# A change to a kernel

A Trainium2 kernel in raw Bass. Each change is traced through the code before it is run; then its result is given, and at the end why.

## The inputs

From the reference program:

~~~python
D_MODEL = 1024
BATCH = 1
SEQ = 1024
DEPTH = 1
MEM_LEN = 256
RW_HEADS = 8
RW_HEAD_DIM = 64
RW_WIDTH = RW_HEADS * RW_HEAD_DIM
DECAY_LORA = 64
AAA_LORA = 64
GATE_LORA = 128
RW_COLS = 3 * RW_WIDTH + DECAY_LORA + AAA_LORA + GATE_LORA
GN_EPS = 64e-5
ML_HEADS = 4
ML_HEAD_DIM = 128
ML_WIDTH = ML_HEADS * ML_HEAD_DIM
ML_CONV = 4
ML_CHUNK = 64
ML_COLS = 4 * ML_WIDTH + 2 * ML_HEADS
ML_NORM_EPS = 1e-6
IN_COLS = RW_COLS + ML_COLS + 2 * D_MODEL
D_FF = 2816
FFN_HALF = 0.5
XA_HEADS = 4
XA_HEAD_DIM = D_MODEL // XA_HEADS
NORM_EPS = 1e-5
kernel_name = "hybrid_rwkv7_mlstm_macaron_memxattn"
~~~

The reference program's inputs, by name, type and shape:

~~~text
x: float32 [1, 1024, 1024]
mem: float32 [1, 256, 1024]
ffn1_norm: float32 [1, 1024]
ffn1_w_gate: float32 [1, 1024, 2816]
ffn1_w_up: float32 [1, 1024, 2816]
ffn1_w_down: float32 [1, 2816, 1024]
mix_norm: float32 [1, 1024]
w_in: float32 [1, 1024, 5896]
rw_mu: float32 [1, 1792]
rw_w0: float32 [1, 512]
rw_w2: float32 [1, 64, 512]
rw_a0: float32 [1, 512]
rw_a2: float32 [1, 64, 512]
rw_g2: float32 [1, 128, 512]
rw_k_k: float32 [1, 512]
rw_k_a: float32 [1, 512]
rw_r_k: float32 [1, 8, 64]
rw_gn_w: float32 [1, 512]
rw_gn_b: float32 [1, 512]
ml_conv_w: float32 [1, 4, 1024]
ml_conv_b: float32 [1, 1024]
ml_i_b: float32 [1, 4]
ml_f_b: float32 [1, 4]
ml_norm: float32 [1, 512]
w_up_rw: float32 [1, 512, 1024]
w_up_ml: float32 [1, 512, 1024]
w_out: float32 [1, 1024, 1024]
xa_norm: float32 [1, 1024]
mem_norm: float32 [1, 1024]
xa_wq: float32 [1, 1024, 1024]
xa_wkv: float32 [1, 1024, 2048]
xa_wo: float32 [1, 1024, 1024]
ffn2_norm: float32 [1, 1024]
ffn2_w_gate: float32 [1, 1024, 2816]
ffn2_w_up: float32 [1, 1024, 2816]
ffn2_w_down: float32 [1, 2816, 1024]
final_norm: float32 [1024]
~~~

## The kernel

This version passes the check below. Parts that the changes do not touch are left out, as marked.

~~~python
from contextlib import ExitStack, nullcontext
import numpy as np
import concourse.bass as bass
from concourse import mybir
P = 128
D = 1024
T = 1024
KD = D // P
HALF = 512
NHALF = T // HALF
MEM = 256
FF = 2816
FFC = FF // P
FF_PARTS = (8, 8, 6)
SEG = 128
NSEG = T // SEG
NH = 8
HD = 64
RC = 4
MH = 4
XH = 4
RW_UNITS = 14
ML_UNITS = 16
LEVELS = 7
DEC = SEG + 1
# ... lines 26 to 53 left out
class Steps:
    def __init__(self, sem, names):
        self.sem, self.names, self.n = sem, names, len(names)
        self.where = {name: k + 1 for k, name in enumerate(names)}
        self.next = 0
        assert len(self.where) == self.n
    def sig(self, name):
        assert self.names[self.next % self.n] == name, (name, self.names[self.next % self.n])
        self.next += 1
        return self.sem, 1
    def at(self, name, it):
        return self.sem, (it + 1) * self.n + self.where[name]
L_PE, L_ACT, L_POOL = ["lora"], ["th", "ad", "tw", "ta", "gt"], ["kkr", "sq"]
# ... lines 67 to 82 left out
B_POOL = ["bvb", "ysq", "y2", "y3", "y4"]
M_PE = ["kT", "vT", "S", "num", "dC", "yT"]
# ... lines 85 to 92 stand in the diff
    sems = {}
    def sem(name):
        if name not in sems:
            sems[name] = ctx.enter_context(nc.semaphore(name))
        return sems[name]
    def dram(name, shape):
        return nc.dram_tensor(name, shape, F32, kind="Internal").ap()
    x_park = dram("x_park", [P, KD, T])
    zrw_d = dram("zrw_d", [RW_UNITS, P, T])
# ... lines 102 to 108 stand in the diff
    end = nc.sbuf_usable_end
    top = {}
    def place(group, after, name, shape, dt=F32):
        at = top.get(group, top[after] if after else base)
        size = int(np.prod(shape[1:])) * 4
        top[group] = at + (size + 63) // 64 * 64
        assert top[group] <= end, (group, name, top[group] - end)
        return nc.alloc_sbuf_tensor_at(name, shape, dt, offset=at)
# ... lines 117 to 120 left out
    zero = nc.alloc_sbuf_tensor_at("zero", [P, 1], F32, offset=top["small"] - 32)
    mx = nc.alloc_sbuf_tensor_at("mx", [P, 4 * XH], F32, offset=top["small"] - 128)
    raw = place("common", "small", "raw", [P, 2, KD * P])
    whi = place("common", "small", "whi", [P, 2, KD * P], F32R)
    wlo = place("common", "small", "wlo", [P, 2, KD * P], F32R)
# ... lines 126 to 130 left out
    edge = end // 64 * 64
# ... lines 132 to 136 left out
    def inside(first, byte, name, shape, dt=F32):
        at = top[first] + byte
# ... lines 139 to 144 stand in the diff
    nt_b = nc.alloc_sbuf_tensor_at("nt_b", [P, T], F32, offset=dead)
    nms_b = nc.alloc_sbuf_tensor_at("nms_b", [P, T], F32, offset=dead + ROW)
# ... lines 147 to 157 left out
    kst = place("proj", "common", "kst", [P, 2, MEM])
    assert top["proj"] <= top["x"] + 6 * ROW
# ... lines 160 to 201 stand in the diff
    KB = 1024
    qT = in_h(0, "qT", [P, KD, T])
    kTx = in_h(32 * KB, "kTx", [P, KD, MEM])
    vx = in_h(40 * KB, "vx", [P, 2, D])
    qs = in_h(48 * KB, "qs", [P, KD, SEG])
    sx = in_h(52 * KB, "sx", [P, XH, MEM])
    px = in_h(56 * KB, "px", [P, XH, MEM])
    pxt = in_h(60 * KB, "pxt", [P, XH, 2, SEG])
    G = [nc.alloc_psum_tensor(f"G{n}", [P, NHALF, HALF], F32) for n in range(4)]
    def flat(ap):
        return ap.rearrange("p a b -> p (a b)")
# ... lines 213 to 219 left out
    credit = 64
# ... lines 221 to 226 left out
    kv_out = [sem("kv_out0"), sem("kv_out1")]
# ... lines 228 to 232 left out
    raw_in = [sem("raw_in0"), sem("raw_in1")]
    hi_made = sem("hi_made")
    split_made = sem("split_made")
    unit_used = sem("unit_used")
    act_free = sem("act_free")
    dve_free = sem("dve_free")
    phase_end = sem("phase_end")
# ... lines 240 to 246 left out
    z_out = [sem("z_out0"), sem("z_out1")]
    silu_made = sem("silu_made")
    store = sem("store")
    nsq_act = Steps(sem("nsq_act"), ["sq0", "sq1"])
    nsq_dve = Steps(sem("nsq_dve"), ["add0", "add1"])
    nh_act = Steps(sem("nh_act"), ["c0", "c1"])
    nh_dve = Steps(sem("nh_dve"), ["l0", "l1"])
    mh_act = Steps(sem("mh_act"), ["c0", "c1"])
    mh_dve = Steps(sem("mh_dve"), ["h0", "h1", "l0", "l1"])
# ... lines 256 to 262 stand in the diff
    mg_act = Steps(sem("mg_act"), ["h0", "h1"])
    mg_dve = Steps(sem("mg_dve"), ["p0", "q0", "mo0", "l0", "p1", "q1", "mo1", "l1"])
    l_pe, l_act, l_pool = (Steps(sem(n), x) for n, x in (("l_pe", L_PE), ("l_act", L_ACT), ("l_pool", L_POOL)))
    f_pe, f_act, f_dve, f_pool = (Steps(sem(n), x) for n, x in (
        ("f_pe", F_PE), ("f_act", F_ACT), ("f_dve", F_DVE), ("f_pool", F_POOL)))
    b_pe, b_act, b_dve, b_pool = (Steps(sem(n), x) for n, x in (
        ("b_pe", B_PE), ("b_act", B_ACT), ("b_dve", B_DVE), ("b_pool", B_POOL)))
# ... lines 270 to 283 stand in the diff
            stream += [(["rw_in"], RW_UNITS, 8, 0), (["ml_in"], ML_UNITS, 8, 0), (["if_in"], 1, 8, 0),
                       (["ga_in", "kv_a", "gb_in", "kv_b"], KD, 8, 0), (["up"], KD, 8, 0), (["w_out"], KD, 8, 0),
                       (["wq"], KD, 8, 0), (["wo"], KD, 8, 0)]
        first = 0
        for part, c_ in enumerate(FF_PARTS):
# ... lines 289 to 291 left out
    def runs():
        u = 0
        for names, n, tiles, first in stream:
            yield names, n, tiles, first, u
            u += n * len(names)
    block = ctx.enter_context(nc.Block())
# ... lines 298 to 304 stand in the diff
            self.dve += dve
            self.a += a
# ... lines 307 to 309 left out
    def barrier(eng, c):
        c.phase += 1
        eng.drain().then_inc(phase_end, 1)
        eng.wait_ge(phase_end, 3 * c.phase)
    def loop(eng, n):
        return eng.Fori(0, n) if n > 1 else nullcontext(0)
    def pipelined(eng, iteration, ahead=None):
        if ahead:
            ahead(0)
            iteration(0, True, False)
            with eng.Fori(1, NSEG - 1) as i:
                iteration(i, True, True)
            iteration(NSEG - 1, True, True, more=False)
        else:
            iteration(0, True, False)
            with eng.Fori(1, NSEG) as i:
                iteration(i, True, True)
        iteration(NSEG, False, True)
    def pairs_of(g):
        return g[:, :, 0:2 * (SEG + 1)].rearrange("p b (h v) -> p b h v", h=2)
    def bank_act(n):
        return G[n % 2]
    def bank_dve(n):
        return G[2 + n % 2]
    @block.sync
    def _(sp):
        def segment(ap, i):
            return ap.rearrange("u p t -> p u t")[:, :, bass.ds(i * SEG, SEG)]
        def iteration(i, front, back):
            if front:
                sp.wait_ge(*f_dve.at("Ab", i - 1))
                sp.wait_ge(*f_pool.at("rho", i - 1))
                sp.dma_start(zs[:], segment(zrw_d, i)).then_inc(zs_in, 16)
                sp.wait_ge(*m_act.at("D", i - 1))
                cols = bass.ds(i * SEG, SEG)
# ... lines 345 to 362 stand in the diff
                sp.wait_ge(split_made, u + (credit - 1))
# ... lines 364 to 369 stand in the diff
                    for j, name in enumerate(names):
                        o = r * m + j
                        load((u0 + o) % 2, name, i * rounds + (r + first), i * (rounds * m) + (u0 + o))
    @block.gpsimd
    def _(pool):
        pool.sem_inc(split_made, credit)
        pool.sem_inc(hi_made, credit)
        for s in POOL_STEPS:
            pool.sem_inc(s.sem, s.n)
# ... lines 379 to 384 stand in the diff
            pool.wait_ge(*l_pool.at("kkr", i))
            tt(ksq[:], kk[:], kk[:], ALU.mult).then_inc(*l_pool.sig("sq"))
# ... lines 387 to 400 stand in the diff
                pool.wait_ge(rows_in, i * 32 + 32)
                tt(ab[:, 0], ab[:, 0], copies(C_ADD, MH), ALU.add).then_inc(*M.sig("arg"))
                pool.wait_ge(*f_dve.at("kmod", i))
                tt(rkb[:], zs[:, 0:4, :], kmod[:], ALU.mult).then_inc(*F.sig("rk"))
                pool.wait_ge(*F.at("rk", i))
                tt(rkb[:], rkb[:], vbc("rw_r_k", SEG), ALU.mult).then_inc(*F.sig("rkb"))
                pool.wait_ge(*f_act.at("Pi", i))
# ... lines 408 to 413 stand in the diff
            if not front:
                output()
                return
            pool.wait_ge(*m_act.at("D", i))
# ... lines 418 to 420 left out
            for n in range(1, MASKED + 1):
                for e, x in enumerate(SETS):
# ... lines 423 to 426 left out
                    part = slice(e * RC, (e + 1) * RC)
# ... lines 428 to 430 left out
            tt(CN[:], CN[:], Eb[:, :, SEG - 1:SEG].to_broadcast([P, MH, SEG + 1]), ALU.mult).then_inc(*M.sig("dec"))
            if back:
# ... lines 433 to 438 stand in the diff
            w, total = tiles * P, n * len(names)
            def split(k, u, turn, behind=2, hi=None, lo=None):
                hi = whi[:, k, 0:w] if hi is None else hi
                lo = wlo[:, k, 0:w] if lo is None else lo
                pool.wait_ge(unit_used, u + (credit + 1 - behind))
                pool.wait_ge(raw_in[k], turn * 16)
                nc.gpsimd.tensor_tensor(hi, raw[:, k, 0:w], zero[:].to_broadcast([P, w]),
                                        ALU.add).then_inc(hi_made, 1)
                pool.wait_ge(hi_made, u + (credit + 1))
                nc.gpsimd.tensor_tensor(lo, raw[:, k, 0:w], hi.bitcast(F32), ALU.subtract).then_inc(split_made, 1)
            def gates_and_memory(i, behind):
                for r in range(len(names)):
# ... lines 451 to 453 left out
                    hi, lo = (xhi, xlo) if r % 2 else (whi, wlo)
                    split(u % 2, i * 4 + u, turn, behind[r], hi[:, s, :], lo[:, s, :])
            if len(names) == 4:
                gates_and_memory(0, (2, 4, 3, 4))
                with pool.Fori(1, n) as i:
                    gates_and_memory(i, (4, 4, 4, 4))
                continue
# ... lines 461 to 466 stand in the diff
                    u = u0 + r
                    split(u % 2, i * rounds + u, i + (u // 2 + 1))
    @block.tensor
    def _(pe):
# ... lines 471 to 474 left out
        def tile3(dst, k, t, hi, lo, start, stop, wh=whi, wl=wlo):
            wh, wl = wh[:, k, t * P:(t + 1) * P], wl[:, k, t * P:(t + 1) * P]
# ... lines 477 to 494 stand in the diff
        def act_bank(n):
            pe.wait_ge(act_free, n + (credit - 1))
        def dve_bank(n):
            pe.wait_ge(dve_free, n + (credit - 1))
        def pairs(n, first, body):
            if first:
                body(0, True)
                with pe.Fori(1, n // 2) as i:
                    body(i, False)
            else:
                with loop(pe, n // 2 if n > 1 else 1) as i:
                    body(i, False)
        def gemm(n, by, tiles=8, hi=hhi, lo=hlo, chunk_ready=None, after_first=None):
            count = c.act if by == "act" else c.dve
            def body(i, first):
                for r in range(min(n, 2)):
                    (act_bank if by == "act" else dve_bank)(i * 2 + (count + r))
                    unit_ready(i * 2 + (c.unit + r))
                    bank = (bank_act if by == "act" else bank_dve)(count + r)
                    product(bank, (c.unit + r) % 2, range(tiles), hi, lo,
                            chunk_ready if first and r == 0 else None).then_inc(unit_used, 1)
                    if first and r == 0 and after_first:
                        after_first()
# ... lines 518 to 535 left out
                def body(i, first):
                    for r in range(2):
                        act_bank(i * 2 + (c.act + r))
                        unit_ready(i * 4 + (c.unit + 2 * r))
                        product(bank_act(c.act + r), (c.unit + 2 * r) % 2, range(KD), hhi, hlo,
                                norm_chunk if first and r == 0 else None).then_inc(unit_used, 1)
                        if first and r == 0:
                            norm(nt, T)
                            c.norm += 4
                        dve_bank(i * 2 + (c.dve + r))
                        unit_ready(i * 4 + (c.unit + 2 * r + 1))
                        product(bank_dve(c.dve + r), (c.unit + 2 * r + 1) % 2, range(KD), hhi,
                                hlo).then_inc(unit_used, 1)
# ... lines 549 to 562 left out
        def iteration(i, front, back, more=True):
            F, B, M = f_pe, b_pe, m_pe
# ... lines 565 to 732 left out
            for r in range(RC):
                last = nc.tensor.matmul(g2[:, 0, r * P:(r + 1) * P], loraw[:, 1, r * P:(r + 1) * P], gsig[:],
                                        start=True, stop=True)
# ... lines 736 to 743 stand in the diff
                            dve_bank(i * 2 + (c.dve + n))
                        else:
# ... lines 746 to 757 stand in the diff
                for r in range(2):
                    gate, kv, s = c.unit + 2 * r, c.unit + 2 * r + 1, (c.unit + r) % 2
# ... lines 760 to 762 left out
                    if part == "keys":
                        dve_bank(i * 2 + (c.dve + r))
                        unit_ready(i * 4 + kv)
                        bank = bank_dve(c.dve + r)
# ... lines 767 to 769 left out
                    else:
                        bank = bank_dve(c.dve)
# ... lines 772 to 774 left out
                        for m in range(2):
                            rows, dst = slice(m * P, (m + 1) * P), bank[:, m, 0:MEM]
                            for t in range(RC):
                                h, l = memhi[:, r * RC + t, rows], memlo[:, r * RC + t, rows]
                                wh, wl = xhi[:, s, t * MEM:(t + 1) * MEM], xlo[:, s, t * MEM:(t + 1) * MEM]
                                nc.tensor.matmul(dst, h, wh, start=r == 0 and t == 0, stop=False)
                                nc.tensor.matmul(dst, h, wl, start=False, stop=False)
# ... lines 782 to 790 stand in the diff
                    for m in range(2):
                        last = nc.tensor.transpose(flat(g1[:])[:, (2 * h + m) * P:(2 * h + m + 1) * P],
# ... lines 793 to 809 stand in the diff
                last.then_inc(*xo_pe.sig("O"))
# ... lines 811 to 817 left out
        pe.wait_ge(*mh_dve.at("l1", 3))
        gates_and_memory(0, RC, "keys")
        for n in range(RC):
            gates_and_memory(RC + n, 1, "values")
# ... lines 822 to 828 stand in the diff
        gemm(KD, "dve", chunk_ready=merged_chunk)
# ... lines 830 to 836 stand in the diff
        norm(nt_b[:], T)
    @block.scalar
# ... lines 839 to 845 stand in the diff
        activation = nc.scalar.activation
# ... lines 847 to 850 left out
        def split_chunks(gain, hi, ready, park=False):
# ... lines 852 to 862 left out
        def residual(gain, hi, park=False):
            def ready(k):
# ... lines 865 to 886 left out
        def ffn(gain, hi, nms, park=False):
# ... lines 888 to 930 left out
        def project_ml():
# ... lines 932 to 960 left out
            for n in range(RC):
# ... lines 962 to 970 stand in the diff
            act.wait_ge(zs_in, i * 16 + 16)
            activation(lora[0:HD, :], zs[0:HD, 12, :], ACT.Tanh).then_inc(*l_act.sig("th"))
            activation(lora[HD:P, :], zs[HD:P, 12, :], ACT.Copy).then_inc(*l_act.sig("ad"))
            act.wait_ge(*l_pe.at("lora", i))
# ... lines 975 to 984 left out
        def iteration(i, front, back, more=True):
            F, B, M = f_act, b_act, m_act
            j = i - 1
            g0, g1, g2, m0, m1 = G[0], G[1], G[2], G[3][:, 0, :], G[3][:, 1, :]
            if front:
# ... lines 990 to 995 left out
                activation(flat(Pp[:]), flat(dec[:]), ACT.Exp, scale=-KAPPA).then_inc(*F.sig("P"))
                activation(flat(Pi[:]), flat(dec[:]), ACT.Exp, scale=KAPPA).then_inc(*F.sig("Pi"))
                act.wait_ge(*f_dve.at("ssc", i))
                activation(flat(rinv[:]), flat(ssc[:]), ACT.Ln, scale=2.0 ** 20).then_inc(*F.sig("lnn"))
# ... lines 1000 to 1009 stand in the diff
                    rows = slice(e * HD, (e + 1) * HD)
                    activation(flat(Ys[rows]), g2[rows, e, :], ACT.Copy).then_inc(*B.sig(f"Y{e}"))
# ... lines 1012 to 1026 left out
            def output_root():
                act.wait_ge(*b_dve.at("ve", j))
                activation(flat(yrs[:]), flat(yve[:]), ACT.Ln).then_inc(*B.sig("lnv"))
                act.wait_ge(*B.at("lnv", j))
# ... lines 1031 to 1037 stand in the diff
            for e, x in enumerate(SETS):
                act.wait_ge(*f_dve.at(f"A{x}", i))
                activation(half(Ar, e), half(Am, e), ACT.Copy).then_inc(*F.sig(f"Ar{x}"))
# ... lines 1041 to 1063 left out
            act.wait_ge(*f_pe.at("Wst", i))
            activation(flat(W1m[:]), g2[:, 1, :], ACT.Copy).then_inc(*F.sig("W1c"))
            act.wait_ge(*f_pe.at("Z", i))
# ... lines 1067 to 1073 stand in the diff
        def mlstm_rows():
            act.wait_ge(dve_seq, ROWS_SEQ + 1)
            activation(arow[:], grow[:], ACT.Abs).then_inc(act_seq, 1)
            act.wait_ge(act_seq, c.seq + 1)
            activation(nrow[:], arow[:], ACT.Exp, scale=-1.0).then_inc(act_seq, 1)
# ... lines 1079 to 1099 stand in the diff
                    activation(hhi[:, i * 2 + r, :], mo[:, r, :], ACT.Copy).then_inc(*mg_act.sig(f"h{r}"))
                    if more:
                        load_gates(i + 1, r)
            with act.Fori(0, KD // 2 - 1) as i:
# ... lines 1104 to 1118 stand in the diff
                    last = activation(sx[:, h, :], flat(g0[:])[:, h * MEM:(h + 1) * MEM], ACT.Exp, scale=XA_SCALE,
                                      bias=mx[:, XH + h:XH + h + 1], accum_out=mx[:, 2 * XH + h:2 * XH + h + 1])
                last.then_inc(*xp_act.sig("e"))
            if back:
                act.wait_ge(*xo_pe.at("O", j))
                activation(ahi[:, :, bass.ds(j * SEG, SEG)], flat(g2[:]).rearrange("p (k t) -> p k t", k=KD),
                           ACT.Copy).then_inc(*xo_act.sig("hi"))
# ... lines 1126 to 1128 left out
        for dst, src in const_loads:
# ... lines 1130 to 1139 left out
        barrier(act, c)
        act.dma_start(loraw[:, 0, :], a["lora_wa"]).then_inc(x_in, 16)
        act.dma_start(loraw[:, 1, :], a["lora_g"]).then_inc(x_in, 16)
# ... lines 1143 to 1152 stand in the diff
            act.dma_start(xT[:, k, :], x_park[:, k, :]).then_inc(xc_in[k], 16)
        residual("xa_norm", ahi)
        norm_root(nms_b[:], nrx[:])
        for r in range(2):
            act.wait_ge(kv_out[r], (RC + RC // 2 + 1) * 16)
        act.dma_start(kTx[:], k_d.rearrange("k p m -> p k m")).then_inc(kv_in, 16)
        for n in range(RC):
            act.dma_start(vx[:, :, n * MEM:(n + 1) * MEM], v_d[n]).then_inc(kv_in, 16)
# ... lines 1161 to 1167 stand in the diff
        norm_root(nms_b[:], nrx[:])
        for k in range(KD):
# ... lines 1170 to 1173 left out
    def _(dve):
# ... lines 1175 to 1179 left out
        tt, ts, stt = nc.vector.tensor_tensor, nc.vector.tensor_scalar, nc.vector.scalar_tensor_tensor
# ... lines 1181 to 1204 left out
        def residual(scale, gain, hi, lo, t, loaded=None):
# ... lines 1206 to 1334 left out
        def iteration(i, front, back):
            F, B, M = f_dve, b_dve, m_dve
# ... lines 1337 to 1340 left out
            def three(ap):
                return ap.rearrange("p (n t) -> p n t", t=SEG)
# ... lines 1343 to 1372 left out
            if front:
                dve.wait_ge(*f_act.at("rinv", i))
                newton(F, ("n1", "n2", "rin"), rinv, ssc, nw, i)
                tt(kk[:], kk[:], rinv[:], ALU.mult).then_inc(*F.sig("kk"))
                dve.wait_ge(*F.at("kk", i))
                tt(kka[:], kk[:], ga[:], ALU.mult).then_inc(*F.sig("kka"))
                dve.wait_ge(*f_act.at("Pi", i))
# ... lines 1380 to 1385 stand in the diff
                dve.wait_ge(*B.at("dS", j))
                tt(St[:], St[:], pend[:].to_broadcast([P, RC, HD]), ALU.mult).then_inc(*B.sig("S"))
# ... lines 1388 to 1430 left out
            for n in range(1, LEVELS):
# ... lines 1432 to 1453 left out
                if n == 3:
# ... lines 1455 to 1465 left out
                    for h in range(MH):
                        last = ts(hm[:, h, :], hm[:, h, :], mmv[:, h, 0:1], mrs[:, h:h + 1], ALU.subtract, ALU.mult)
                    last.then_inc(*M.sig("yn"))
# ... lines 1469 to 1476 stand in the diff
                    gram("Mu", Mu, G[3], C_UPEQ)
                if n == 6:
# ... lines 1479 to 1496 left out
        def mlstm_rows():
            for n in range(NSEG):
                cols = slice(n * SEG, (n + 1) * SEG)
# ... lines 1500 to 1503 left out
            step(nc.vector.tensor_copy(erow[:, 0:SEG], arow[:, 0:SEG]))
            before = mrow[:].rearrange("p (n t) -> p n t", n=NSEG)[:, 0:NSEG - 1, SEG - 1:SEG]
# ... lines 1506 to 1520 stand in the diff
                    dve.wait_ge(sg_in[r], i * 32 + 32)
                    dve.wait_ge(*S.at(f"l{r}", i - 1))
                    banks = [bank_act(c.act + n) if r else bank_dve(c.dve + n) for n in range(2)]
                    tt(mo[:, r, :], sg[:, r, 0, :], flat(banks[0][:]), ALU.mult).then_inc(*S.sig(f"p{r}"))
                    tt(sg[:, r, 1, :], sg[:, r, 1, :], flat(banks[1][:]), ALU.mult).then_inc(*S.sig(f"q{r}"))
                    dve.wait_ge(*S.at(f"q{r}", i))
                    dve.sem_inc(act_free if r else dve_free, 2)
                    tt(mo[:, r, :], mo[:, r, :], sg[:, r, 1, :], ALU.add).then_inc(*S.sig(f"mo{r}"))
                    dve.wait_ge(*mg_act.at(f"h{r}", i))
# ... lines 1530 to 1536 stand in the diff
                dve.wait_ge(*xp_pe.at("S", i))
                nc.vector.reduce_max(mx[:, 0:XH], flat(g0[:]).rearrange("p (h m) -> p h m", h=XH),
                                     AX_X).then_inc(*S.sig("mx"))
# ... lines 1540 to 1547 left out
            if back:
                dve.wait_ge(*xo_act.at("hi", j))
                cols = bass.ds(j * SEG, SEG)
# ... lines 1551 to 1575 left out
        for m in (Bm, Mv, Mu, St, dec, CN):
            step(nc.vector.memset(m[:], 0.0))
# ... lines 1578 to 1585 stand in the diff
        def queries(first, n):
            for k in range(first, first + n):
                output_ready(c.unit)
                tt(qT[:, k, :], flat(bank_act(c.act)[:]), nrx[:], ALU.mult).then_inc(act_free, 1)
# ... lines 1590 to 1596 stand in the diff
        norm_root(T, nms_b[:], nrx[:], nt_b[:])
        assert c.seq == FINAL_SEQ, c.seq
# ... lines 1599 to 1634 left out
        at = 0
        for part, c in enumerate(FF_PARTS):
# ... lines 1637 to 1673 left out
~~~

## The check

Each version is built for the chip and then run in the instruction-level simulator with its race detector on. The run must end, and the outputs must be finite and agree with the reference within bounds. A version can fail by a data race, a semaphore race, a deadlock, NaN or inf, wrong values, a read of memory that it has not written, or a refusal by the build. The simulator fills memory that was never written with NaN and refuses most reads of bytes that still belong to an earlier tile.

## Change 1, to the kernel above

~~~diff
--- before.py
+++ after.py
@@ -85,8 +85,9 @@
 M_ACT = ["E", "nm", "ktok", "vtok", "D", "aden", "lnv", "rsv"]
 M_DVE = ["P", "qe", "dmax", "rec", "hm", "st", "mv", "ve", "C", "g1", "g2", "g3", "yn", "y1"]
 M_POOL = ["arg", "kw", "zg", "dec"]
-XP_PE, XP_ACT, XP_DVE = ["S"], ["q", "e"], ["mx", "nmx", "r", "p"]
-XO_PE, XO_ACT, XO_DVE = ["T", "O"], ["pt", "hi"], ["lo"]
+XQ_ACT = ["q"]
+XP_PE, XP_ACT, XP_DVE = ["S"], ["e"], ["mx", "nmx", "r", "p"]
+XO_PE, XO_ACT, XO_DVE = ["T", "O"], ["pt0", "pt1", "hi"], ["lo"]
 ROWS_SEQ, ROWS_ACT, FINAL_SEQ = 15, 3, 53
 def layer_kernel(nc, a, out):
     ctx = ExitStack()
@@ -102,7 +103,6 @@
     zml_d = dram("zml_d", [ML_UNITS, P, T])
     rows_d = dram("rows_d", [4, MH, T])
     gates_d = dram("gates_d", [2, KD, P, T])
-    y_d = dram("y_d", [KD, P, T])
     k_d = dram("k_d", [KD, P, MEM])
     v_d = dram("v_d", [KD // 2, P, 2, MEM])
     base = (nc.sbuf_base + 63) // 64 * 64
@@ -139,6 +139,7 @@
         assert at + int(np.prod(shape[1:])) * 4 <= edge
         return nc.alloc_sbuf_tensor_at(name, shape, dt, offset=at)
     ROW = 4 * T
+    h_at = top["common"] - 2 * KD * ROW
     nt_a, nms_a = inside("x", 6 * ROW, "nt_a", [P, T]), inside("x", 7 * ROW, "nms_a", [P, T])
     nrm = inside("x", 8 * ROW, "nrm", [P, T])
     dead = base + 4 * C_LOW
@@ -160,42 +161,49 @@
     xhi = inside("x", 6 * ROW, "xhi", [P, 2, KD * P], F32R)
     xlo = inside("x", 9 * ROW, "xlo", [P, 2, KD * P], F32R)
     vst = inside("x", 11 * ROW, "vst", [P, 2, 2, MEM])
-    zs = place("mix", "small", "zs", [P, RW_UNITS, SEG])
-    loraw = place("mix", "small", "loraw", [P, 2, RC * P])
-    lora = place("mix", "small", "lora", [P, SEG])
-    gsig = place("mix", "small", "gsig", [P, SEG])
-    dec, cum, Pp, Pi = (place("mix", "small", n, [P, RC, DEC]) for n in ("dec", "cum", "Pp", "Pi"))
-    hend, pend = (place("mix", "small", n, [P, RC, 1]) for n in ("hend", "pend"))
-    idr = place("mix", "small", "idr", [P, RC * P], F32R)
     def mix(name, shape=(P, RC, SEG), dt=F32):
         return place("mix", "small", name, list(shape), dt)
-    kk, ksq, rkb, ssc, rinv, nw, ga, kmod, alpha, beta, kap, rho, gout, bv, atok, btok, ktok, vtok, W1m = (
-        mix(n) for n in ("kk", "ksq", "rkb", "ssc", "rinv", "nw", "ga", "kmod", "alpha", "beta", "kap", "rho", "gout",
-                         "bv", "atok", "btok", "ktok", "vtok", "W1m"))
-    gu, kka = rkb, nw
-    Am, Bm, Mv, Mu, Uf = (mix(n, (P, NH, SEG)) for n in ("Am", "Bm", "Mv", "Mu", "Uf"))
-    Ar, Ur, Tr, Wr, Qr = (mix(n, (P, NH, SEG), F32R) for n in ("Ar", "Ur", "Tr", "Wr", "Qr"))
-    AL = mix("AL", (P, 2, NH, SEG), F32R)
+    def block(n):
+        return (P, n, SEG)
+    zs, loraw, lora, gsig = mix("zs", block(RW_UNITS)), mix("loraw", (P, 2, RC * P)), mix("lora", (P, SEG)), mix("gsig", (P, SEG))
+    dec, cum = mix("dec", (P, RC, DEC)), mix("cum", (P, RC, DEC))
+    idr = mix("idr", (P, RC * P), F32R)
+    kk, ksq, kap = mix("kk"), mix("ksq"), mix("kap")
+    assert top["mix"] >= h_at
+    rho, gout, bv, btok, ktok, vtok, W1m = (mix(n) for n in ("rho", "gout", "bv", "btok", "ktok", "vtok", "W1m"))
+    Uf, Mv, Mu = (mix(n, block(NH)) for n in ("Uf", "Mv", "Mu"))
     Zm, Un = mix("Zm", (P, NH, HD)), mix("Un", (P, NH, HD))
     St, S0s = mix("St", (P, RC, HD)), mix("S0s", (P, RC, HD))
-    Ys, ysq, yve, yrs, bvb, yo = (mix(n) for n in ("Ys", "ysq", "yve", "yrs", "bvb", "yo"))
+    hend, pend = mix("hend", (P, RC, 1)), mix("pend", (P, RC, 1))
+    Ys, ysq, yve, yrs, bvb = (mix(n) for n in ("Ys", "ysq", "yve", "yrs", "bvb"))
     ynw = ysq
-    zm = mix("zm", (P, ML_UNITS, SEG))
+    assert top["mix"] <= top["common"]
+    Pp, Pi = mix("Pp", (P, RC, DEC)), mix("Pi", (P, RC, DEC))
+    rkb, ssc, rinv, nw, ga, kmod, alpha, beta, atok = (
+        mix(n) for n in ("rkb", "ssc", "rinv", "nw", "ga", "kmod", "alpha", "beta", "atok"))
+    gu, kka = rkb, nw
+    Am, Bm = mix("Am", block(NH)), mix("Bm", block(NH))
+    Ar, Ur, Tr, Wr, Qr = (mix(n, block(NH), F32R) for n in ("Ar", "Ur", "Tr", "Wr", "Qr"))
+    AL = mix("AL", (P, 2, NH, SEG), F32R)
+    zm = mix("zm", block(ML_UNITS))
     ab, tk = mix("ab", (P, 2, MH, SEG)), mix("tk", (P, 2, MH))
-    Eb, Db, Pb, qe, kw, mktok, hm, myo = (mix(n) for n in ("Eb", "Db", "Pb", "qe", "kw", "mktok", "hm", "myo"))
+    Eb, Db, Pb, qe, kw, mktok, hm = (mix(n) for n in ("Eb", "Db", "Pb", "qe", "kw", "mktok", "hm"))
     nmt, aden, mve, mrs, mnw = (mix(n, (P, MH)) for n in ("nmt", "aden", "mve", "mrs", "mnw"))
     mst, mmv = mix("mst", (P, MH, 6)), mix("mmv", (P, MH, 2))
     mvx, CN = (mix(n, (P, MH, SEG + 1)) for n in ("mvx", "CN"))
+    assert top["mix"] <= end // 64 * 64 - 4 * 4096
+    yres = mix("yres", (P, KD, T))
+    uhi, ulo = mix("uhi", (P, 1, KD * P), F32R), mix("ulo", (P, 1, KD * P), F32R)
+    uraw = nc.alloc_sbuf_tensor_at("uraw", [P, 1, KD * P], F32, offset=top["mix"] - KD * P * 4)
+    assert top["mix"] <= edge
     ifr, brow, nrow, mrow, arow, erow, grow = (
         nc.alloc_sbuf_tensor_at(n, [MH, T], F32, offset=end // 64 * 64 - (7 - k) * 4096)
         for k, n in enumerate(("ifr", "brow", "nrow", "mrow", "arow", "erow", "grow")))
-    assert top["mix"] <= end // 64 * 64 - 4 * 4096 and top["x"] + 12 * ROW <= end // 64 * 64 - 7 * 4096
+    assert top["x"] + 12 * ROW <= end // 64 * 64 - 7 * 4096
     yhi = place("merge", "common", "yhi", [P, KD, T], F32R)
     ylo = place("merge", "common", "ylo", [P, KD, T], F32R)
-    ysg = place("merge", "common", "ysg", [P, 2, T])
     sg = place("merge", "common", "sg", [P, 2, 2, T])
     mo = place("merge", "common", "mo", [P, 2, T])
-    h_at = top["common"] - 2 * KD * ROW
     def in_h(byte, name, shape, dt=F32):
         assert byte + int(np.prod(shape[1:])) * 4 <= 2 * KD * ROW
         return nc.alloc_sbuf_tensor_at(name, shape, dt, offset=h_at + byte)
@@ -256,7 +264,6 @@
     rp_dve = Steps(sem("rp_dve"), [f"{x}{r}" for r in range(2) for x in "sdm"])
     cv_dve = Steps(sem("cv_dve"), [f"{x}{r}" for r in range(2) for x in ("s", "t0", "t1", "t2", "t3")])
     gt_dve = sem("gt_dve")
-    sp_in = [sem("sp_in0"), sem("sp_in1")]
     sp_act = Steps(sem("sp_act"), ["c0", "c1"])
     sp_dve = Steps(sem("sp_dve"), ["l0", "l1"])
     sg_in = [sem("sg_in0"), sem("sg_in1")]
@@ -270,14 +277,15 @@
     m_pe, m_act, m_dve, m_pool = (Steps(sem(n), x) for n, x in (
         ("m_pe", M_PE), ("m_act", M_ACT), ("m_dve", M_DVE), ("m_pool", M_POOL)))
     xp_pe, xp_act, xp_dve = (Steps(sem(n), x) for n, x in (("xp_pe", XP_PE), ("xp_act", XP_ACT), ("xp_dve", XP_DVE)))
+    xq_act = Steps(sem("xq_act"), XQ_ACT)
     xo_pe, xo_act, xo_dve = (Steps(sem(n), x) for n, x in (("xo_pe", XO_PE), ("xo_act", XO_ACT), ("xo_dve", XO_DVE)))
     zs_in, zm_in, rows_out, rows_in = sem("zs_in"), sem("zm_in"), sem("rows_out"), sem("rows_in")
-    yr_out, ym_out = sem("yr_out"), sem("ym_out")
-    ACT_STEPS = (nsq_act, nh_act, mh_act, sp_act, mg_act, l_act, f_act, b_act, m_act, xp_act, xo_act)
+    ACT_STEPS = (nsq_act, nh_act, mh_act, sp_act, mg_act, l_act, f_act, b_act, m_act, xq_act, xp_act, xo_act)
     DVE_STEPS = (nsq_dve, nh_dve, mh_dve, rp_dve, cv_dve, sp_dve, mg_dve, f_dve, b_dve, m_dve, xp_dve, xo_dve)
     PE_STEPS = (l_pe, f_pe, b_pe, m_pe, xp_pe, xo_pe)
     POOL_STEPS = (l_pool, f_pool, b_pool, m_pool)
-    MIX_FREE, MIX_READY, MIX_DONE = 1, 2, 3
+    MIX_FREE, MIX_READY = 1, 2
+    LAST = NSEG - 1
     stream = []
     for f in (1, 2):
         if f == 2:
@@ -298,7 +306,7 @@
     class Count:
         def __init__(self):
             self.unit = self.act = self.dve = self.seq = self.phase = self.a = 0
-            self.norm = self.norms = self.sq = self.z = self.silu = self.split = 0
+            self.norm = self.norms = self.sq = self.z = self.silu = 0
         def advance(self, unit=0, act=0, dve=0, a=0, z=0, norm=0, norms=0):
             self.unit += unit
             self.act += act
@@ -345,18 +353,15 @@
                 sp.dma_start(ab[:], rows_d[0:2, :, cols].unsqueeze(0).to_broadcast([P, 2, MH, SEG])).then_inc(rows_in, 16)
                 sp.dma_start(tk[:], rows_d[2:4, :, cols].rearrange("k h t -> t k h"),
                              allow_slow_non_contiguous=True).then_inc(rows_in, 16)
-            if back:
-                sp.wait_ge(*m_dve.at("y1", i - 1))
-                sp.dma_start(segment(y_d[RC:KD], i - 1), myo[:]).then_inc(ym_out, 16)
-            if front:
                 sp.dma_start(zm[:], segment(zml_d, i)).then_inc(zm_in, 16)
         def mixers_io():
             sp.wait_ge(phase_end, 3 * MIX_FREE)
             for k, row in enumerate((arow, erow, grow, mrow)):
                 sp.dma_start(rows_d[k], row[:]).then_inc(rows_out, 16)
             sp.wait_ge(rows_out, 4 * 16)
+            sp.dma_start(uraw[:, 0, :], a["up"][0]).then_inc(raw_in[u0 % 2], 16)
             pipelined(sp, iteration)
-            sp.wait_ge(phase_end, 3 * MIX_DONE)
+            sp.wait_ge(*f_pe.at("gate", LAST))
         for names, n, tiles, first, u0 in runs():
             w, m = tiles * P, len(names)
             def load(k, name, idx, u):
@@ -364,6 +369,9 @@
                 sp.dma_start(raw[:, k, 0:w], a[name][idx]).then_inc(raw_in[k], 16)
             if names == ["up"]:
                 mixers_io()
+                for o in range(1, n):
+                    load((u0 + o) % 2, "up", o, u0 + o)
+                continue
             rounds = 1 if m % 2 == 0 or n == 1 else 2
             with loop(sp, n // rounds) as i:
                 for r in range(rounds):
@@ -379,6 +387,11 @@
         tt = nc.gpsimd.tensor_tensor
         def copies(col, n=NH):
             return con(col).unsqueeze(1).to_broadcast([P, n, P])
+        def split_unit(u, src, hi, lo):
+            pool.wait_ge(raw_in[u % 2], (u // 2 + 1) * 16)
+            tt(hi, src, zero[:].to_broadcast([P, KD * P]), ALU.add).then_inc(hi_made, 1)
+            pool.wait_ge(hi_made, u + (credit + 1))
+            tt(lo, src, hi.bitcast(F32), ALU.subtract).then_inc(split_made, 1)
         def ahead(i):
             pool.wait_ge(zs_in, i * 16 + 16)
             tt(kk[:], zs[:, 4:8, :], vbc("rw_k_k", SEG), ALU.mult).then_inc(*l_pool.sig("kkr"))
@@ -387,14 +400,14 @@
         def iteration(i, front, back, more=True):
             F, B, M = f_pool, b_pool, m_pool
             j = i - 1
+            up = next(u for names, n, tiles, first, u in runs() if names == ["up"])
             def output():
                 pool.wait_ge(*b_dve.at("y1", j))
                 tt(Ys[:], Ys[:], vbc("rw_gn_w", SEG), ALU.mult).then_inc(*B.sig("y2"))
                 pool.wait_ge(*B.at("y2", j))
                 tt(Ys[:], Ys[:], bvb[:], ALU.add).then_inc(*B.sig("y3"))
                 pool.wait_ge(*B.at("y3", j))
-                pool.wait_ge(yr_out, i * 16)
-                tt(yo[:], Ys[:], gout[:], ALU.mult).then_inc(*B.sig("y4"))
+                tt(yres[:, RC:KD, bass.ds(j * SEG, SEG)], Ys[:], gout[:], ALU.mult).then_inc(*B.sig("y4"))
             if back:
                 tt(bvb[:], bv[:], vbc("rw_gn_b", SEG), ALU.add).then_inc(*B.sig("bvb"))
             if front:
@@ -408,6 +421,8 @@
                 tt(kap[:], kmod[:], Pi[:, :, 1:DEC], ALU.mult).then_inc(*F.sig("kap"))
                 pool.wait_ge(*b_pe.at("Y", j))
                 tt(rho[:], zs[:, 0:4, :], Pp[:, :, 1:DEC], ALU.mult).then_inc(*F.sig("rho"))
+            if not front:
+                split_unit(up + 1, raw[:, (up + 1) % 2, :], whi[:, (up + 1) % 2, :], wlo[:, (up + 1) % 2, :])
             if back:
                 pool.wait_ge(*b_dve.at("yc", j))
                 tt(ysq[:], Ys[:], Ys[:], ALU.mult).then_inc(*B.sig("ysq"))
@@ -433,6 +448,8 @@
                 output()
             if more:
                 ahead(i + 1)
+            else:
+                split_unit(up, uraw[:, 0, :], uhi[:, 0, :], ulo[:, 0, :])
         nc.gpsimd.memset(zero[:], 0.0).then_inc(zero_made, 1)
         pool.wait_ge(zero_made, 1)
         for names, n, tiles, first, u0 in runs():
@@ -461,6 +478,9 @@
             if names == ["up"]:
                 pool.wait_ge(phase_end, 3 * MIX_READY)
                 pipelined(pool, iteration, ahead)
+                for u in range(u0 + 2, u0 + n):
+                    split(u % 2, u, u // 2 + 1, 3 if u == u0 + 2 else 2)
+                continue
             rounds = 2 if total > 1 else 1
             with loop(pool, total // rounds) as i:
                 for r in range(rounds):
@@ -477,18 +497,19 @@
             nc.tensor.matmul(dst, wh, hi, start=start, stop=False)
             nc.tensor.matmul(dst, wh, lo, start=False, stop=False)
             return nc.tensor.matmul(dst, wl, hi, start=False, stop=stop)
-        def product(bank, k, tiles, hi, lo, chunk_ready=None):
+        def product(bank, k, tiles, hi, lo, chunk_ready=None, wh=whi, wl=wlo):
             if chunk_ready:
                 for n, t in enumerate(tiles):
                     chunk_ready(t)
                     for h in range(NHALF):
                         cols = slice(h * HALF, (h + 1) * HALF)
-                        last = tile3(bank[:, h, :], k, t, hi[:, n, cols], lo[:, n, cols], n == 0, n == len(tiles) - 1)
+                        last = tile3(bank[:, h, :], k, t, hi[:, n, cols], lo[:, n, cols], n == 0, n == len(tiles) - 1,
+                                     wh, wl)
                 return last
             for h in range(NHALF):
                 cols = slice(h * HALF, (h + 1) * HALF)
                 for n, t in enumerate(tiles):
-                    last = tile3(bank[:, h, :], k, t, hi[:, n, cols], lo[:, n, cols], n == 0, n == len(tiles) - 1)
+                    last = tile3(bank[:, h, :], k, t, hi[:, n, cols], lo[:, n, cols], n == 0, n == len(tiles) - 1, wh, wl)
             return last
         def unit_ready(u):
             pe.wait_ge(split_made, u + (credit + 1))
@@ -736,8 +757,25 @@
             last.then_inc(*F.sig("gate"))
         def merge():
             def output_chunk(t):
-                pe.wait_ge(*sp_dve.at(f"l{t % 2}", t // 2))
-            def body(i, first):
+                pe.wait_ge(*sp_dve.at(f"l{t % 2}", 2 + t // 2))
+            def half(bank, k, n, ready=None, wh=whi, wl=wlo):
+                part = slice(n * RC, (n + 1) * RC)
+                return product(bank, k, range(n * RC, (n + 1) * RC), yhi[:, part, :], ylo[:, part, :], ready, wh, wl)
+            k = (c.unit + 1) % 2
+            print("MLBANK", [x is bank_dve(c.dve + 1) for x in G])
+            dve_bank(c.dve + 1)
+            unit_ready(c.unit)
+            pe.wait_ge(*sp_dve.at("l1", 1))
+            pe.wait_ge(*b_act.at("Un", LAST))
+            half(bank_dve(c.dve + 1), 0, 1, None, uhi, ulo)
+            act_bank(c.act + 1)
+            unit_ready(c.unit + 1)
+            pe.wait_ge(*b_dve.at("dS", LAST))
+            half(bank_act(c.act + 1), k, 1)
+            pe.wait_ge(*b_dve.at("ve", LAST))
+            half(bank_dve(c.dve), 0, 0, output_chunk, uhi, ulo).then_inc(unit_used, 1)
+            half(bank_act(c.act), k, 0).then_inc(unit_used, 1)
+            with pe.Fori(1, KD // 2) as i:
                 for r in range(2):
                     for n in range(2):
                         if r == 0:
@@ -746,12 +784,8 @@
                             act_bank(i * 2 + (c.act + n))
                         if n == 0:
                             unit_ready(i * 2 + (c.unit + r))
-                        bank = bank_dve(c.dve + n) if r == 0 else bank_act(c.act + n)
-                        last = product(bank, (c.unit + r) % 2, range(n * RC, (n + 1) * RC),
-                                       yhi[:, n * RC:(n + 1) * RC, :], ylo[:, n * RC:(n + 1) * RC, :],
-                                       output_chunk if first and r == 0 else None)
+                        last = half(bank_dve(c.dve + n) if r == 0 else bank_act(c.act + n), (c.unit + r) % 2, n)
                     last.then_inc(unit_used, 1)
-            pairs(KD, True, body)
             c.advance(unit=KD, act=KD, dve=KD)
         def gates_and_memory(first, n, part):
             with loop(pe, n) as i:
@@ -782,9 +816,19 @@
                                 last = nc.tensor.matmul(dst, l, wh, start=False, stop=r == 1 and t == RC - 1)
                     last.then_inc(unit_used, 1)
             c.advance(unit=4 * n, act=2 * n, dve=2 * n if part == "keys" else n)
-        def attend(i, front, back):
+        def attend(i, front, back, more=True):
             g0, g1, g2, g3 = G
             j = i - 1
+            def scores(heads):
+                for h in heads:
+                    for n in range(2):
+                        last = nc.tensor.matmul(flat(g0[:])[:, h * MEM:(h + 1) * MEM], qs[:, 2 * h + n, :],
+                                                kTx[:, 2 * h + n, :], start=n == 0, stop=n == 1)
+                return last
+            if front:
+                pe.wait_ge(*xp_act.at("e", i - 1))
+                pe.wait_ge(*xq_act.at("q", i))
+                scores(range(XH - 1))
             if back:
                 pe.wait_ge(*xp_dve.at("p", j))
                 for h in range(XH):
@@ -793,17 +837,12 @@
                                                    px[:, h, m * P:(m + 1) * P], con(C_ID))
                 last.then_inc(*xo_pe.sig("T"))
             if front:
-                pe.wait_ge(*xp_act.at("e", i - 1))
-                pe.wait_ge(*xp_act.at("q", i))
-                for h in range(XH):
-                    for n in range(2):
-                        last = nc.tensor.matmul(flat(g0[:])[:, h * MEM:(h + 1) * MEM], qs[:, 2 * h + n, :],
-                                                kTx[:, 2 * h + n, :], start=n == 0, stop=n == 1)
-                last.then_inc(*xp_pe.sig("S"))
+                scores(range(XH - 1, XH)).then_inc(*xp_pe.sig("S"))
             if back:
-                pe.wait_ge(*xo_act.at("pt", j))
                 pe.wait_ge(*xo_dve.at("lo", j - 1))
                 for n in range(KD):
+                    if n % (KD // 2) == 0:
+                        pe.wait_ge(*xo_act.at(f"pt{n // (KD // 2)}", j))
                     for m in range(2):
                         last = nc.tensor.matmul(flat(g2[:])[:, n * P:(n + 1) * P], vx[:, m, n * P:(n + 1) * P],
                                                 pxt[:, n // 2, m, :], start=m == 0, stop=m == 1)
@@ -822,7 +861,6 @@
         barrier(pe, c)
         barrier(pe, c)
         pipelined(pe, iteration, ahead)
-        barrier(pe, c)
         merge()
         def merged_chunk(t):
             pe.wait_ge(*mg_dve.at(f"l{t % 2}", t // 2))
@@ -830,7 +868,7 @@
         gemm(KD, "act", hi=ahi, lo=alo, chunk_ready=norm_chunk, after_first=lambda: norm(nt_b[:], T))
         c.norm += 4
         barrier(pe, c)
-        pipelined(pe, attend)
+        pipelined(pe, attend, lambda i: None)
         barrier(pe, c)
         gemm(KD, "dve", hi=ahi, lo=alo)
         ffn(nt_b[:])
@@ -839,7 +877,7 @@
     def _(act):
         c = Count()
         act.sem_inc(act_free, credit)
-        for s in (*z_out, *kv_out, silu_made, yr_out, ym_out):
+        for s in (*z_out, *kv_out, silu_made):
             act.sem_inc(s, 16)
         for s in ACT_STEPS:
             act.sem_inc(s.sem, s.n)
@@ -962,9 +1000,6 @@
                 gates_and_memory(RC + n, 1, "values")
             for r in range(2):
                 act.wait_ge(z_out[r], (c.z + 1) * 16)
-        def store_output(j):
-            act.wait_ge(*b_pool.at("y4", j))
-            act.dma_start(y_d[0:RC].rearrange("r p t -> p r t")[:, :, bass.ds(j * SEG, SEG)], yo[:]).then_inc(yr_out, 16)
         def ahead_gate(i):
             activation(gsig[:], zs[:, 13, :], ACT.Tanh, scale=0.5).then_inc(*l_act.sig("gt"))
         def ahead(i, gate=True):
@@ -1000,10 +1035,17 @@
                 act.wait_ge(*F.at("lnn", i))
                 activation(flat(rinv[:]), flat(rinv[:]), ACT.Exp, scale=-0.5,
                            bias=cst[:, C_RSC:C_RSC + 1]).then_inc(*F.sig("rinv"))
+            if not front:
+                act.wait_ge(*m_dve.at("y1", LAST))
+                split_output(0)
+                split_output(1)
             if back:
                 act.wait_ge(*b_pe.at("U", j))
                 activation(Un[:].rearrange("p (e r) v -> p e (r v)", e=2), G[3][:, :, 0:RC * HD], ACT.Copy,
                            scale=-1.0).then_inc(*B.sig("Un"))
+                if not front:
+                    split_output(2)
+                    split_output(3)
                 act.wait_ge(*b_pe.at("Y", j))
                 act.wait_ge(*b_pool.at("y4", j - 1))
                 for e in range(2):
@@ -1031,7 +1073,7 @@
                 activation(flat(yrs[:]), flat(yrs[:]), ACT.Exp, scale=-0.5).then_inc(*B.sig("rsv"))
             if not front:
                 output_root()
-                store_output(j)
+                first_gates()
                 return
             def half(ap, e):
                 return ap[:, e * RC:(e + 1) * RC, :].rearrange("p n t -> p (n t)")
@@ -1067,7 +1109,7 @@
             activation(flat(Zm[:]), g0[:, 0, :], ACT.Copy).then_inc(*F.sig("Zc"))
             act.wait_ge(*f_pe.at("gate", i))
             if back:
-                store_output(j)
+                act.wait_ge(*b_pool.at("y4", j))
             activation(flat(gout[:]), g2[:, 0, :], ACT.Copy).then_inc(*F.sig("gev"))
             if more:
                 ahead_gate(i + 1)
@@ -1079,21 +1121,19 @@
             act.wait_ge(act_seq, c.seq + 2)
             activation(nrow[:], nrow[:], ACT.Ln, bias=1.0).then_inc(act_seq, 1)
             c.seq += 3
-        def split_load(src, hi):
-            with act.Fori(0, KD // 2) as i:
-                for r in range(2):
-                    act.wait_ge(*sp_dve.at(f"l{r}", i + (c.split - 1)))
-                    act.dma_start(ysg[:, r, :], src[i * 2 + r]).then_inc(sp_in[r], 16)
-                for r in range(2):
-                    act.wait_ge(sp_in[r], (i + (c.split + 1)) * 16)
-                    activation(hi[:, i * 2 + r, :], ysg[:, r, :], ACT.Copy).then_inc(*sp_act.sig(f"c{r}"))
-            c.split += 4
-        def merge():
-            def load_gates(i, r):
-                for n in range(2):
-                    act.dma_start(sg[:, r, n, :], gates_d[n, i * 2 + r]).then_inc(sg_in[r], 16)
+        def split_output(n):
+            activation(yhi[:, (n + RC) % KD, :], yres[:, n, :], ACT.Copy).then_inc(*sp_act.sig(f"c{n % 2}"))
+        def load_gates(i, r):
+            for n in range(2):
+                act.dma_start(sg[:, r, n, :], gates_d[n, i * 2 + r]).then_inc(sg_in[r], 16)
+        def first_gates():
+            act.wait_ge(*sp_dve.at("l1", 1))
             for r in range(2):
                 load_gates(0, r)
+        def merge():
+            act.wait_ge(*b_pool.at("y4", LAST))
+            for n in range(RC, KD):
+                split_output(n)
             def chunks(i, more):
                 for r in range(2):
                     act.wait_ge(*mg_dve.at(f"mo{r}", i))
@@ -1104,15 +1144,19 @@
                 chunks(i, True)
             chunks(KD // 2 - 1, False)
             c.advance(unit=KD, act=KD, dve=KD)
-        def attend(i, front, back):
+        def next_queries(i):
+            act.wait_ge(*xp_pe.at("S", i - 1))
+            activation(qs[:], qT[:, :, bass.ds(i * SEG, SEG)], ACT.Copy).then_inc(*xq_act.sig("q"))
+        def attend(i, front, back, more=True):
             g0, g1, g2, g3 = G
             j = i - 1
-            if front:
-                act.wait_ge(*xp_pe.at("S", i - 1))
-                activation(qs[:], qT[:, :, bass.ds(i * SEG, SEG)], ACT.Copy).then_inc(*xp_act.sig("q"))
             if back:
                 act.wait_ge(*xo_pe.at("T", j))
-                activation(pxt[:].rearrange("p h m t -> p (h m t)"), flat(g1[:]), ACT.Copy).then_inc(*xo_act.sig("pt"))
+                for m in range(2):
+                    activation(pxt[:, 2 * m:2 * m + 2].rearrange("p h m t -> p (h m t)"), g1[:, m, :],
+                               ACT.Copy).then_inc(*xo_act.sig(f"pt{m}"))
+            if front and more:
+                next_queries(i + 1)
             if front:
                 act.wait_ge(*xp_dve.at("nmx", i))
                 for h in range(XH):
@@ -1143,10 +1187,6 @@
         act.wait_ge(x_in, 4 * 16)
         barrier(act, c)
         pipelined(act, iteration, ahead)
-        act.wait_ge(yr_out, (NSEG + 1) * 16)
-        act.wait_ge(ym_out, (NSEG + 1) * 16)
-        barrier(act, c)
-        split_load(y_d, yhi)
         merge()
         act.wait_ge(unit_used, c.unit + credit)
         for k in range(KD):
@@ -1161,7 +1201,7 @@
         c.advance(unit=KD, act=KD)
         act.wait_ge(kv_in, (1 + RC) * 16)
         barrier(act, c)
-        pipelined(act, attend)
+        pipelined(act, attend, next_queries)
         barrier(act, c)
         residual("ffn2_norm", hhi)
         ffn(None, None, nms_b[:])
@@ -1380,6 +1420,9 @@
                 tt(alpha[:], kk[:], Pp[:, :, 0:SEG], ALU.mult).then_inc(*F.sig("alpha"))
                 dve.wait_ge(*F.at("kka", i))
                 tt(beta[:], kka[:], Pi[:, :, 1:DEC], ALU.mult).then_inc(*F.sig("beta"))
+            if not front:
+                for n in range(RC):
+                    split_output(n)
             if back:
                 dve.wait_ge(*b_pe.at("dS", j))
                 tt(St[:], S0s[:], g1[:, 1, 0:RC * HD].rearrange("p (r v) -> p r v", r=RC), ALU.add).then_inc(*B.sig("dS"))
@@ -1469,8 +1512,7 @@
                 if n == 4:
                     dve.wait_ge(*m_pe.at("yT", i))
                     dve.wait_ge(*m_pool.at("zg", i))
-                    dve.wait_ge(ym_out, i * 16 + 16)
-                    tt(myo[:], three(m0), zm[:, 12:16, :], ALU.mult).then_inc(*M.sig("y1"))
+                    tt(yres[:, 0:RC, bass.ds(i * SEG, SEG)], three(m0), zm[:, 12:16, :], ALU.mult).then_inc(*M.sig("y1"))
                     if back:
                         output_norm()
                 if n == 5:
@@ -1506,15 +1548,14 @@
             step(tt(erow[:, SEG:T].rearrange("p (n t) -> p n t", n=NSEG - 1),
                     arow[:, SEG:T].rearrange("p (n t) -> p n t", n=NSEG - 1),
                     before.to_broadcast([MH, NSEG - 1, SEG]), ALU.add))
-        def split_load(hi, lo):
-            with dve.Fori(0, KD // 2) as i:
-                for r in range(2):
-                    dve.wait_ge(*sp_act.at(f"c{r}", i + c.split))
-                    tt(lo[:, i * 2 + r, :], ysg[:, r, :], hi[:, i * 2 + r, :].bitcast(F32),
-                       ALU.subtract).then_inc(*sp_dve.sig(f"l{r}"))
-            c.split += 4
+        def split_output(n):
+            t = (n + RC) % KD
+            dve.wait_ge(*sp_act.at(f"c{n % 2}", n // 2))
+            tt(ylo[:, t, :], yres[:, n, :], yhi[:, t, :].bitcast(F32), ALU.subtract).then_inc(*sp_dve.sig(f"l{n % 2}"))
         def merge():
             S = mg_dve
+            for n in range(RC, KD):
+                split_output(n)
             with dve.Fori(0, KD // 2) as i:
                 for r in range(2):
                     output_ready(i * 2 + (c.unit + r))
@@ -1530,7 +1571,7 @@
                     tt(hlo[:, i * 2 + r, :], mo[:, r, :], hhi[:, i * 2 + r, :].bitcast(F32),
                        ALU.subtract).then_inc(*S.sig(f"l{r}"))
             c.advance(unit=KD, act=KD, dve=KD)
-        def attend(i, front, back):
+        def attend(i, front, back, more=True):
             S, (g0, g1, g2, g3) = xp_dve, G
             j = i - 1
             if front:
@@ -1578,8 +1619,6 @@
         step(nc.vector.memset(mvx[:], 1.0))
         barrier(dve, c)
         pipelined(dve, iteration)
-        barrier(dve, c)
-        split_load(yhi, ylo)
         merge()
         residual(1.0, "xa_norm", ahi, alo, nt_b[:], x_reloaded)
         norm_root(T, nms_b[:], nrx[:], nt_b[:])
@@ -1590,7 +1629,7 @@
                 c.advance(unit=1, act=1)
         queries(0, KD)
         barrier(dve, c)
-        pipelined(dve, attend)
+        pipelined(dve, attend, lambda i: None)
         barrier(dve, c)
         residual(1.0, "ffn2_norm", hhi, hlo, nt_b[:])
         ffn(None, None, None, nt_b[:], nms_b[:])
~~~

### Trace

1. Diff in order.
- XQ_ACT splits "q" off; "pt" becomes pt0/pt1.
- y_d, yo, myo, ysg, sp_in, yr_out, ym_out and MIX_DONE go.
- The mix group is reordered; yres, uhi, ulo, uraw are added at its top; sg and mo move down 8 KiB.
- SP: uraw load early, raw loads after gate of LAST.
- Pool: split_unit twice; y4 writes yres.
- PE: four halves of the first two "up" units, in four banks, with per-bank waits; a print; attend reordered.
- ACT: split_output, first_gates, next_queries; a barrier removed.
- DVE: split_output, y1 into yres; the same barrier removed.

2. Byte map relative to top["small"]. raw, whi, wlo take 0..24576 and h_at must be at most the 24704 reached by kap (7168+4096+512+512+2112+2112+2048+3·2048), so hhi/hlo take 24576..90112. The next names reach bvb at 67840, inside common. Pp/Pi end at 72064, atok 90496, Bm 98688, Qr 119168, AL 127360, zm 135552, tk 139712, hm 154048, CN 158784. yres is 158784..191552, uhi to 195648, ulo to 199744; uraw aliases ulo exactly. merge: yhi 90112..122880, ylo to 155648, sg to 172032, mo to 180224.

3. Does sg overwrite yres? Its end covers chunks n=0..2 and 960 bytes of n=3. first_gates waits `sp_dve.at("l1", 1)`, value 2·2+2=6; with 2 initial increments that is four splits, n=0..3. mo covers n=3..5, but DVE writes mo after its `output_ready` wait on unit_used, whose PE half with `output_chunk` waited for DVE's splits 4..7, each of which waited for ACT's read. Closed.

4. uraw in place: `tt(lo, src, hi...)` reads and writes the same element addresses, and hi is complete through hi_made. The top rows (arow, erow, grow, mrow) may lie under yres or uraw; SP waits `rows_out, 4 * 16` first, and y1 depends on rows_in issued after that. Closed.

5. Unit counters. raw_in[u0%2] gets uraw's 16 as unit u0, so (u0//2+1)·16 matches. Unit u0+2 loads only once split_made has reached u0+1, so no two loads share a count. `split(..., 3)` at u0+2 waits unit_used for all units before u0: whi slot u0%2 was not used by u0 itself, which sits in uhi. At u0+3 it waits for both first units. The product halves increment unit_used once each for u0 and u0+1. Closed.

6. raw, whi and wlo lie over zs, loraw, lora, gsig, dec, cum, idr, kk, ksq, kap. SP waits f_pe "gate" of LAST before loading raw; Pool's split of up+1 waits that load. PE's front work needs rho and the masked sets, which cover the two waits that guarded a zs reload. Whether a back iteration reads idr stands in omitted lines.

7. yhi 4..7 lie on Ur..AL. ACT has waited f_pe "gate" of LAST, so PE is finished there. ylo 4..7 lie on ab..mst; DVE writes after its whole LAST iteration and after y1. The names kept low (W1m, Mv, Mu, Zm, btok, ktok, St, Ys) fit a back pass. Order between ACT and DVE: c0..c3 need U, dS needs Un; no cycle appears.

8. PSUM halves. Is each bank free? With even counts the order is G[3] after Un, G[1] after dS, G[2] after ve, G[0] after those. The Un wait covers ACT's G[3] read; y1 of LAST, behind l1, covers m0. ve covers both Y copies out of g2. The parity of c.dve after if_in and the bank of the mean and variance products are on omitted lines; the printed waits suit G[3] first. The print itself alters nothing. The Trainium skill (PSUM page) says first_mm clears a whole 2 KiB bank, and each half owns whole banks, so groups do not collide.

9. gout: store_output waited y4 of j; the new line `act.wait_ge(*b_pool.at("y4", j))` keeps it. y4 and y1 write distinct columns per segment, so the dropped yr_out/ym_out waits had no remaining buffer to protect.

10. attend. ACT's ahead(0) waits S at value 1, met initially. At i=3 PE does heads 0..2, T(2), head 3, S(3); ACT does pt0, pt1, q(4) after S(3), then e(3) after nmx. e(2) precedes scores(3) on g0. O reads pxt heads 0,1 after pt0 and heads 2,3 after pt1. T(j) follows O(j-1) on PE, which had waited pt1(j-1), so g1 is free. LAST has more=False, so no q past the end. Closed.

11. What else lay where yres now lies? Old mix ended at 158784+2·2048=162880 and yres extends it to 191552. `vst = inside("x", 11 * ROW, ...)` is at top["x"]+45056. If x holds xT after common, top["x"] is 122880 and vst is 167936..172032: outside old mix, inside yres chunks 2 and 3. The old assert `top["x"] + 12 * ROW <= end - 7 * 4096` is then 200704 <= end-small, which also lets 199744 fit. The placement of x itself is omitted.

12. Who reads vst last? Stores of vst to v_d count on kv_out. The printed wait for all of them is `act.wait_ge(kv_out[r], (RC + RC // 2 + 1) * 16)`, that is 112 = 16 initial + four key stores + two value stores, and it stands after merge. The end of the projection waits z_out only. `barrier` is a drain plus phase_end, which does not include a DMA's completion; the DMA page of the Trainium skill says only the full completion count shows a DMA finished, and that one queue does not order two DMAs.

13. First trip: DVE at i=0, level 4, writes `yres[:, 0:RC, 0:128]`. Chunk 2 is 166976..171072, its first 512 bytes 166976..167488; chunk 3 starts at 171072, its 512 bytes are 171072..171584, within vst slot 1 (169984..172032). Chunk 2's later segments, from i=2, reach slot 0 (from 167936). The waits before that write are yT and zg; neither is a kv_out wait. The final value stores read vst with no printed kv_out wait ahead of it.

14. Weighing. Counters, aliases and attention close. The likely open access is y1 (and later segments) into bytes of vst, whose last DMA to v_d has its kv_out wait after merge. It depends on the omitted placement of x and on no omitted earlier kv_out wait; the second open place is the bank parity of step 8. Both would appear as a data race. The forecast is a data race, with moderate confidence.

Verdict before the run: it fails with a data race (chance of passing: 46 in 100).

### Result

The version failed with a data race.

~~~text
RaceCondition: Single-core race (core 0)
WRITE(zm_136) without proper synchronization with prior op READ(zm_136) which is PE instruction #5862, but this WRITE is only synchronized with PE instructions through #5861. The current op is SDMA packets on HWDGE queue of SP (qSPDynamicHW) engines 0,1,2,3,4,5,6,7,8,9,10,11,12,13,14,15 (#143 on engine 0).
Prior Instruction I-4521 :  PE Matmult wait:S[m_act]>=11 out=[dt.float32@G3_set:[[1024, 128], [1, 128]]] in=[dt.float32@zm_136_set:[[2048, 128], [1, 128]], dt.float32@zm_136_set+512:[[2048, 128], [1, 128]]] start_tensor_calc=True stop_tensor_calc=True tile_size=(128, 128) tile_position=(0, 0) 
Current Instruction I-458 :  SP DMACopy out=[dt.float32@zm_136_set:[[2048, 128], [128, 16], [1, 128]], R64[SP_bcreg0_lo:SP_bcreg0_hi]] in=[dt.float32@zml_d_set:R[SP_tmp_444][[1024, 128], [131072, 16], [1, 128]], R64[SP_bcreg0_lo:SP_bcreg0_hi]] queue=qSPDynamicHW mode=Copy oob_is_err=True cce_op=AluOpType.bypass single_packet=False ant_dge_precooked=True  update:S[zm_in]+=16
~~~

## Trying a fix

The refused write is SP's load of `zm` on `qSPDynamicHW`. The earlier access is PE #5862, a matmul reading two blocks of `zm` into G3; SP is ordered only through #5861. Its `m_act` wait of 11 is 8+3, "ktok" of segment 0, so the load is likely segment 1's.

The change deleted SP's wait for `m_dve` "y1" of i-1 with the `myo` store. That wait also guarded `zm`: y1 follows yT and zg and itself reads `zm[:, 12:16, :]`. The remaining wait for "D" does not cover this matmul. The repair must restore y1 immediately before the load.

Steps 11-13 suspected a similar reuse: `yres` likely overlies `vst`, whose last DMA has its `kv_out` wait only after merge. ACT's last barrier before the mixers can carry the `kv_out` wait.

~~~diff
--- before.py
+++ after.py
@@ -354,4 +354,5 @@
                 sp.dma_start(tk[:], rows_d[2:4, :, cols].rearrange("k h t -> t k h"),
                              allow_slow_non_contiguous=True).then_inc(rows_in, 16)
+                sp.wait_ge(*m_dve.at("y1", i - 1))
                 sp.dma_start(zm[:], segment(zml_d, i)).then_inc(zm_in, 16)
         def mixers_io():
@@ -1186,4 +1187,6 @@
         act.dma_start(loraw[:, 1, :], a["lora_g"]).then_inc(x_in, 16)
         act.wait_ge(x_in, 4 * 16)
+        for r in range(2):
+            act.wait_ge(kv_out[r], (RC + RC // 2 + 1) * 16)
         barrier(act, c)
         pipelined(act, iteration, ahead)
~~~

The y1 wait orders each `zm` load after the previous segment's readers. At i=0 its value is 14, equal to the initial credit of `M_DVE`, so it adds no cycle. The `kv_out` target is 112, already used later, and all those stores should be issued by then; the barrier carries it to DVE. No space changes. Bank parity, `idr` and the early reuse of low memory rest partly on left-out lines and may hide another race, so a pass is only moderately likely. Chance of passing: 66 in 100.

The patched version failed with a data race.

~~~text
PsumBankConflict: PSUM bank conflict (core 0): DVE READ(G2) and the earlier PE WRITE(G2) both use PSUM bank 5, partitions 0-31, and nothing orders them: the earlier instruction is PE instruction #8799 and engine DVE is only synchronized with PE instructions through #8781. Two engines may not access one 2048-byte PSUM bank within the same 32-partition quadrant at the same time, reads included and whether or not their bytes overlap (here partitions 0-127 on PE and 0-127 on DVE): the bank is one single-ported RAM per partition and the hardware does not arbitrate. On trn2 the NEFF runs to completion and NRT reports TRAINIUM_NC_ERROR_TYPE_PSUM_COLLISION (NRT_EXEC_COMPLETED_WITH_ERR, code 1004), a colliding read can return corrupted data and a colliding Activation or DVE write is mostly dropped; measured for every pairing of a PE write, an Activation read or write and a DVE read or write in one block, clean across quadrants and across banks. Order the two with a semaphore wait, or put them on different banks. (neuron-cc's scheduler fences such pairs, in a pass concourse does not run; Tile 
~~~

### A second try, on top of the first

The `zm` race is gone; a hidden second fault shows. DVE reads G2 bank 5 while ordered through PE #8781; PE #8799, 18 later, writes that bank. The message is cut in its closing advice.

A merge half without `output_chunk` issues 2·4·3 = 24 matmuls, the last twelve into its second bank. If #8781 ends the variance product, #8799 is number 18 of the first half. That half takes `bank_dve(c.dve + 1)`, which is G2 when `c.dve` is odd; the changed lines placed only the Un wait before it and assumed G3. The DVE read is likely the one behind "ve".

The first half therefore needs the ve wait. Moving it there serves either parity and keeps the bank numbering that DVE's merge shares; swapping banks needs more edits. Both early halves can still precede y4.

~~~diff
--- before.py
+++ after.py
@@ -769,4 +769,5 @@
             pe.wait_ge(*sp_dve.at("l1", 1))
             pe.wait_ge(*b_act.at("Un", LAST))
+            pe.wait_ge(*b_dve.at("ve", LAST))
             half(bank_dve(c.dve + 1), 0, 1, None, uhi, ulo)
             act_bank(c.act + 1)
@@ -774,5 +775,4 @@
             pe.wait_ge(*b_dve.at("dS", LAST))
             half(bank_act(c.act + 1), k, 1)
-            pe.wait_ge(*b_dve.at("ve", LAST))
             half(bank_dve(c.dve), 0, 0, output_chunk, uhi, ulo).then_inc(unit_used, 1)
             half(bank_act(c.act), k, 0).then_inc(unit_used, 1)
~~~

Every half now follows Un and ve, so G2 and G3 should have no reader left in the mixers, whichever parity holds; dS still guards G1. The ve step depends only on products issued before merge, so the earlier wait closes no cycle. Counts and space stay as they were. The remaining risk is a third fault in merge or in the reordered attention, such as a bank or a byte range whose last reader stands on left-out lines. Chance of passing: 72 in 100.

The patched version passed the check.

The run confirms the patched version as a whole in the simulator; it was not run on a chip. The `zm` wait cures the first fault. The ve wait ends the bank conflict, but also holds back the `bank_act` half, which had followed Un and dS without it. The second try's "only the Un wait" is too narrow: `dve_bank`, `unit_ready` and the `sp_dve` "l1" wait also stood before the first half, and none of them prevented the conflict. The parity of `c.dve` and the DVE read were guessed, since both stand on left-out lines. The `kv_out` wait is unproven: no message names `vst`.

## Why change 1 failed

A buffer may be reloaded only after its last reader, as the first message says. Before the change, the y1 wait that stood ahead of the `myo` store gave `zm` that order: DVE waits for yT and zg, then reads the gate blocks itself.

The second rule comes from the second message: two engines may not touch one PSUM bank in the same quadrant unless a wait orders them. Before the change, the barrier between the mixers and merge kept DVE's last reads ahead of PE's first merge product. Without it each half must be ordered after its own bank's last reader, and the printed waits were placed for an even `c.dve`.

A chip can be harmed too: the Trainium skill's architecture page calls unsynchronised access to the same memory by independent engines a real hazard, so the next segment's data can reach PE or y1.

The trace in hindsight. Right outcome, but not by the reported cause: step 13 decided on `vst`. The deleted SP wait on y1 was listed in no step, and no step examined the reload of `zm`.

Step 7, "ab..mst": bytes 139264..155648 reach into mvx (154560..156672). In the same step, "c0..c3 need U" is too wide: ACT's first two splits stand before its wait for "U", and only c2 and c3 follow it.

Step 8, "the printed waits suit G[3] first": the step rightly left the parity open and weighed it second. The second run showed a conflict on G2, which fits an odd `c.dve`; the count itself stands on left-out lines.

Step 13, "from i=2": segment 1 of chunk 2 is 167488..168000 and already passes 167936. Steps 11 to 13 rest on the unprinted place of x. Neither message names `vst`, and the patched version added a `kv_out` wait, so neither message bears the `vst` claim out.

To carry over. When a change removes a wait, alone or together with the store behind it, list every later instruction on that queue that the wait also held back, and check each buffer those access, here `zm`, against the earlier accesses that the wait covered. When it removes a barrier, do the same for each SBUF buffer and each PSUM bank, with the bank's number counted and not assumed.
